# A change to a kernel

A Trainium2 kernel in Tile. Each change is traced through the code before it is run; then its result is given, and at the end why.

## The inputs

From the reference program:

~~~python
D_MODEL = 1024
BATCH = 1
SEQ = 512
DEPTH = 1
ATTN_HEADS = 8
KV_HEADS = 2
HEAD_DIM = 64
Q_PER_KV = ATTN_HEADS // KV_HEADS
ATTN_WIDTH = ATTN_HEADS * HEAD_DIM
KV_WIDTH = KV_HEADS * HEAD_DIM
SSM_WIDTH = D_MODEL - ATTN_WIDTH
SSM_GROUP = 16
SSM_GROUPS = SSM_WIDTH // SSM_GROUP
SSM_STATE = 64
CMP_BLOCK = 32
CMP_STRIDE = 16
CMP_HIDDEN = 256
SEL_BLOCK = 64
SEL_TOPN = 16
WINDOW = 512
Q_BLOCK = 128
FORCE_SCORE = 1.0e4
ROPE_THETA = 10000.0
FFN_DIM = 2816
CONV_WIDTH = 3
NORM_EPS = 1e-6
IN_WIDTH = ATTN_WIDTH + 6 * KV_WIDTH + 3 * ATTN_HEADS + SSM_WIDTH
kernel_name = "hymba_nsa_s5_convffn_layer"
_first_inputs = setup_inputs
_narrow_inputs = setup_inputs
~~~

The reference program's inputs, by name, type and shape:

~~~text
x: float32 [1, 512, 1024]
c: float32 [1, 1024]
norm1_g: float32 [1, 1024]
norm2_g: float32 [1, 1024]
normf_g: float32 [1024]
w_ada: float32 [1, 1024, 6144]
b_ada: float32 [1, 6144]
w_in: float32 [1, 1024, 1816]
pe_k: float32 [1, 32, 64]
pe_v: float32 [1, 32, 64]
w_ck1: float32 [1, 2048, 256]
w_ck2: float32 [1, 256, 64]
w_cv1: float32 [1, 2048, 256]
w_cv2: float32 [1, 256, 64]
lam_re: float32 [1, 32, 64]
lam_im: float32 [1, 32, 64]
log_step: float32 [1, 32]
b_re: float32 [1, 32, 64, 16]
b_im: float32 [1, 32, 64, 16]
c_re: float32 [1, 32, 16, 64]
c_im: float32 [1, 32, 16, 64]
d_skip: float32 [1, 32, 16]
w_glu: float32 [1, 512, 512]
b_glu: float32 [1, 512]
attn_norm_g: float32 [1, 512]
ssm_norm_g: float32 [1, 512]
w_o: float32 [1, 1024, 1024]
w_up: float32 [1, 1024, 5632]
conv_w: float32 [1, 3, 5632]
conv_b: float32 [1, 5632]
w_down: float32 [1, 2816, 1024]
~~~

## The kernel

This version passes the check below. Parts that the changes do not touch are left out, as marked.

~~~python
import math
from types import SimpleNamespace
from contextlib import ExitStack
import concourse.bass as bass
import concourse.tile as tile
from concourse import mybir
from concourse._compat import with_exitstack
F32 = mybir.dt.float32
F32R = mybir.dt.float32r
AF = mybir.ActivationFunctionType
ALU = mybir.AluOpType
PSUM = bass.MemoryType.PSUM
PICK = {'pe_p0': 'P', 'ps_mg10': 'pv', 'ps_mg11': 'pv', 'ps_mg13': 'pv', 'ps_mb0': 'pv', 'ps_mb1': 'pv', 'ps_mb2': 'pv', 'ps_mb3': 'pv', 'ps_mc0': 'pv', 'ps_mc1': 'pv', 'ps_mc2': 'pv', 'ps_mc3': 'pv', 'e_bt11a': 'V', 'e_U001': 'A', 'e_U100': 'V', 'e_U110': 'V', 'e_U111': 'A', 'e_U200': 'V', 'e_U300': 'V', 'e_U301': 'A', 'e_U310': 'V', 'ps_sc030': 'ms', 'ps_p3101': 'ms', 'e_hh0': 'P', 'e_We5': 'V', 'e_Z0': 'V', 'e_mx1': 'V', 'e_sm10100': 'A', 'ps_hid01': 'tr', 'e_W3': 'V', 'ps_up6': 'ms', 'ps_ma0': 'tr', 'e_yh1': 'P', 'xn1': 'pt', 'e_hl1': 'P', 'e_hl0': 'P', 'e_hl2': 'P', 'e_hl3': 'P', 'e_hl4': 'P', 'e_hl5': 'P', 'e_hl6': 'P', 'e_hl7': 'P', 'e_inv2': 'P', 'e_g0': 'P', 'ps_p3111': 'ms', 'e_sm00011': 'V', 'e_mx2': 'V', 'e_mx0': 'P', 'e_mx3': 'V', 'e_h21': 'V', 'ps_up3': 'tr', 'ps_up5': 'tr', 'ps_up7': 'tr', 'e_tl300': 'V', 'e_GT0': 'P', 'e_sm30001': 'V', 'e_ro63': 'P', 'e_ro80': 'P', 'e_ro82': 'P', 'e_ro83': 'P', 'e_XV11': 'V', 'e_Y6': 'V', 'ps_oa3': 'acc', 'e_g7': 'P', 'e_gh7': 'P', 'e_gh3': 'P', 'e_gh5': 'P', 'e_gh6': 'P', 'e_tl311': 'V', 'e_gt21': 'V', 'e_sm20101': 'P', 'ps_h23': 'tr', 'e_kt1': 'V', 'e_sm21001': 'P', 'ps_p0100': 'ms', 'e_os0': 'V', 'ps_W5': 'tr', 'ps_kx3': 'ms', 'e_GT3': 'P', 'ps_mrp0': 'pv', 'e_tl001': 'V', 'e_tl011': 'V', 'e_tl100': 'V', 'e_tl101': 'V', 'e_tl111': 'V', 'e_tl200': 'V', 'e_inv1': 'P', 'e_sm30101': 'P', 'e_inq1': 'P', 'e_inq0': 'P', 'e_inq2': 'P', 'e_inq3': 'P', 'ps_hid10': 'tr', 'e_glu0': 'V', 'e_os3': 'V', 'e_dg0': 'P', 'e_h23': 'V', 'ps_mra1': 'pv', 'ps_eup1': 'pv', 'e_sm21000': 'V', 'e_sm10101': 'V', 'e_XV01': 'P', 'e_Y7': 'V', 'ps_gt21': 'acc', 'e_sm00110': 'V', 'e_kt6': 'V', 'ps_cv': 'ms', 'how_g20': 'VP', 'e_hid01': 'V', 'e_hid11': 'V', 'e_sm30010': 'V', 'tl001': 'sw', 'tl101': 'sw', 'e_sm00111': 'P', 'e_dn0': 'P', 'ps_kx1': 'ms', 'e_E30': 'V', 'e_xT30': 'V', 'e_kt7': 'V', 'ps_ssqa3': 'pv', 'ps_h21': 'tr', 'ps_hid11': 'tr', 'e_kt5': 'V', 'e_dn5': 'P', 'e_h20': 'V', 'ps_h22': 'acc', 'h_ps1010': 'P', 'h_ps2111': 'P', 'h_ink0': 'V', 'h_dn0': 'V', 'h_dn1': 'V', 'e_sm11111': 'P', 'h_h21': 'V', 'h_up20': 'P', 'h_up01': 'V', 'h_up11': 'P', 'h_up30': 'P', 'h_up40': 'V', 'h_up41': 'V', 'ps_mp0': 'acc', 'h_inq3': 'V', 'e_sm21111': 'P', 'ps_xT2': 'ms', 'ps_xT0': 'ms', 'ps_xT1': 'ms', 'ps_xT3': 'ms', 'e_Z1': 'A', 'e_os20': 'V', 'hx3': 'pt', 'e_E20': 'V', 'e_oT101': 'P', 'h_oa1': 'V', 'h_oa3': 'V', 'ps_pc200': 'pv', 'mixa3': 'pt', 'h_dn2': 'V', 'ps_p2112': 'ms', 'h_gh1': 'V', 'e_dn2': 'P', 'e_os11': 'V', 'h_h20': 'V', 'h_yh2': 'V', 'ps_gt20': 'tr', 'e_Wc0': 'V', 'e_sy2': 'V', 'e_Z3': 'A', 'h_gh0': 'V', 'h_gh4': 'V', 'hx2': 'pt', 'h_dn3': 'P', 'e_g1': 'P', 'e_xT21': 'V', 'e_sm20111': 'P', 'e_sm00000': 'A', 'e_sm00101': 'P', 'e_sm01001': 'P', 'e_sm01011': 'P', 'e_sm01100': 'V', 'e_sm01101': 'P', 'e_sm01110': 'V', 'e_sm10000': 'A', 'e_sm10011': 'P', 'e_sm11000': 'V', 'e_sm11101': 'P', 'e_sm20001': 'P', 'e_sm20011': 'P', 'e_sm21011': 'P', 'e_sm21101': 'V', 'e_sm30111': 'P', 'e_sm31111': 'P', 'pe_a1': 'P', 'e_inv0': 'P', 'h_hh6': 'V', 'ps_U0': 'tr', 'e_Y2': 'V', 'e_th101': 'V', 'h_inq1': 'V', 'h_inq0': 'V', 'e_xn0': 'P', 'ps_L2': 'tr', 'e_pt2111': 'P', 'ps_p3102': 'ms', 'e_x3': 'P', 'e_oT011': 'P', 'e_a7': 'P', 'e_pt1010': 'P', 'h_inv2': 'V', 'e_x0': 'P', 'e_kt3': 'V', 'ps_mp1': 'acc', 'h_hh5': 'V', 'e_pt0010': 'P', 'e_rowa1': 'V', 'e_kt2': 'V', 'e_sx1': 'V', 'e_inv3': 'P', 'h_yh3': 'V', 'e_XV00': 'P', 'e_sx3': 'V', 'e_sx0': 'V', 'e_sx2': 'V', 'r_adaa00': 'pt', 'r_adaa11': 'pt', 'r_adaa20': 'pt', 'r_adaa21': 'pt', 'r_adaa31': 'pt', 'r_adap00': 'pt', 'r_adap01': 'pt', 'r_adap10': 'pt', 'r_adap11': 'pt', 'r_adap21': 'pt', 'r_adab00': 'mid', 'r_adac00': 'mid', 'r_adac10': 'mid', 'r_adac11': 'mid', 'r_adac20': 'mid', 'r_adac21': 'mid', 'r_adac30': 'mid', 'r_adac31': 'mid', 'r_adag100': 'mid', 'r_adag101': 'mid', 'ada_g20': 'V', 'r_adag110': 'mid', 'r_adag111': 'mid', 'ada_g21': 'V', 'r_adag120': 'mid', 'r_adag121': 'mid', 'ada_g22': 'V', 'r_adag130': 'mid', 'r_adag131': 'mid', 'ada_g23': 'V', 'e_up181': 'P', 'e_hh5': 'V', 'r_adab11': 'pt', 'e_l4': 'V', 'h_up180': 'P', 'e_ro60': 'P', 'ps_up11': 'ms', 'e_up20': 'P', 'e_ro81': 'P', 'e_gh2': 'P', 'h_gh15': 'V', 'e_gl2': 'V', 'e_Wc3': 'A', 'e_up111': 'P', 'e_oa2': 'V', 'h_up121': 'V', 'e_Wc1': 'A', 'ps_zv0': 'tr', 'e_up51': 'P', 'e_gh20': 'P', 'e_up191': 'P', 'e_os21': 'V', 'h_up140': 'P', 'e_Y1': 'V', 'e_os01': 'V', 'e_U101': 'A', 'e_gh11': 'P', 'e_up100': 'P', 'ada_c2': 'V', 'ps_pc001': 'ms', 'e_hid00': 'V', 'e_gc3': 'V', 'e_up141': 'P', 'e_Wc7': 'A', 'ps_W2': 'tr', 'h_dn12': 'P', 'e_dn20': 'P', 'h_up70': 'P', 'e_xn2': 'P', 'h_up141': 'P', 'h_gh8': 'V', 'e_sm31100': 'V', 'h_dn6': 'P', 'h_up81': 'V', 'e_tl310': 'V', 'e_dn10': 'P', 'ps_up9': 'ms', 'e_up190': 'P', 'e_bt10b': 'V', 'e_x2': 'P', 'h_gh10': 'V', 'h_up21': 'V', 'e_AMz': 'V', 'h_up130': 'V'}
ORDER = """
x3 ident c rows x0 x1 x2 sp bc step vt silu p1 dT pw ri a1 bct0 xn0 xn1 bct1 a0 p0 xn2 ws1 Bb1 ws3 xn3 ws0 z0 z1 z2 z3 a2 p2 a3 ws2 p3 z4 z5
z6 z7 zu Bb2 W W1 W2 W0 W4 W3 U0 U1 cst A4 W6 KS W7 mid X W5 wk1 wk2 U2 wk0 wk3 L1 s2 U3 wv0 L2 wv2 L3 L0 zk1 g11 kx1 wv3 zk0 kx0 zk3 kx3 Ss
b2 zk2 wv1 VC zv1 chain g13 kx2 cw g12 g10 b0 zv0 zv2 VV b1 AM1 AM0 zv3 hid0 hid1 hid2 hid3 comp wq0 wq1 wq3 wq2 zq0 qx0 VV3 zq1 zq3 qx3 zq2
qx2 VV5 qx1 M s3 VV0 s1 VV2 VV1 VV6 b3 s0 S00 O00 XV K2 K0 K1 K3 S01 O01 glu0 glu1 VV4 S02 O02 K4 K5 K6 Y0 VV7 S03 O03 K7 Y1 Y2 ys Y3 yT0
S10 yT1 O10 yh ge0 yT3 ge1 yT2 ge2 S11 ge3 S12 O11 xr gl1 gl3 gl0 gl2 gt1 ssq O12 wos R1 woa S13 O13 S20 O20 S21 O21 S22 O22 S23 O23 R0 R2
R3 F1 F0 S30 O30 S31 O31 S32 S33 O32 O33 F2 N0 N1 F3 N2 N3 eu0 eup0 eu1 eup1 cv
"""
SEEN = {}
def kn(name, *opts):
    if opts:
        SEEN.setdefault(name, opts)
    return PICK.get(name, opts[0] if opts else SEEN[name][0])
D = 1024
S = 512
NT = 4
KO = 8
H = 8
G = 32
PS = 64
C = 16
T = 8
NCH = 64
F = 2816
NP = kn("NP", F // 128)
# ... lines 39 to 45 left out
def tile_layer(ctx: ExitStack, tc: tile.TileContext, i, out: bass.AP):
    nc = tc.nc
    V, A, P, PE = nc.vector, nc.scalar, nc.gpsimd, nc.tensor
    EN = {"V": V, "P": P}
    def cpy(e, dst, src, s=None):
# ... lines 51 to 61 left out
    def bc(ap, *dims):
        return bass.AP(tensor=ap.tensor, offset=ap.offset, ap=[list(ap.ap[0])] + [[s, n] for s, n in dims])
    pp = ctx.enter_context(tc.tile_pool(name="psum", bufs=1, space=PSUM))
    pc = ctx.enter_context(tc.tile_pool(name="const", bufs=1))
    p2 = ctx.enter_context(tc.tile_pool(name="mid", bufs=1))
    p1 = ctx.enter_context(tc.tile_pool(name="mixers", bufs=1))
    NB = {"acc": kn("acc", 3, 4, 2), "tr": kn("tr", 2, 1, 3), "ms": kn("ms", 2, 1, 3)}
    NB["pv"] = 8 - sum(NB.values())
    def psum(key, name, *opts):
        o = kn("ps_" + key, *opts)
        return pp.tile([128, 512], F32, tag=o, name=name, bufs=NB[o])
    def raw(name):
        return pc.tile([128, 1024], F32, tag="raw", name=name, bufs=kn("b_raw", 4, 5, 3))
    def unit(name):
        return pc.tile([128, 2, 1024], F32R, tag="unit", name=name, bufs=kn("b_unit", 4, 3, 5))
    def pt(shape, dt, name):
        return p1.tile(shape, dt, tag="pt", name=name, bufs=kn("b_pt", 4, 5, 3))
    def sw(name):
        return p1.tile([128, 512], F32, tag="sw", name=name, bufs=kn("b_sw", 3, 4, 5))
    def f(ap):
        return ap.bitcast(F32)
    def split(hi, lo, src, eng, he="A"):
        cpy(he, hi, src)
        eng.tensor_tensor(out=lo, in0=src, in1=f(hi), op=ALU.subtract)
    def weights(name, loads, n, mk=None, e="V"):
        r = raw("r" + name)
        for dst, src in loads(r):
            nc.sync.dma_start(dst, src)
        u = (mk or unit)("u" + name)
        split(u[:, 0, :n], u[:, 1, :n], r[:, :n], EN[kn("e_" + name, *("VP" if e == "V" else "PV"))], kn("h_" + name, "A", "V", "P"))
        return u
    def mm3(ps, w, m, start, stop):
# ... lines 94 to 100 stand in the diff
            TASKS[name] = fn
            return fn
        return keep
    def per(name, *indices):
        def keep(fn):
            for n in indices:
                args = n if isinstance(n, tuple) else (n,)
                TASKS[name + "".join(map(str, args))] = lambda args=args: fn(*args)
            return fn
        return keep
    ident = pc.tile([128, 128], F32, name="ident")
# ... lines 112 to 120 left out
    def _():
        nc.sync.dma_start(ident, i["ident"])
    @task("c")
    def _():
        nc.sync.dma_start(cT, i["c"].rearrange("(p k) -> p k", k=KO))
    @task("rows")
    def _():
        v.rows = pt([108, 128], F32, "rows")
        nc.sync.dma_start(v.rows, i["vec"])
    @per("x", 0, 1, 2, 3)
    def _(t):
        nc.sync.dma_start(xt[:, t], x_v[:, t])
    def rsqrt(dst, src, scale, eps, name):
        w = p2.tile([128, 1], F32, tag="rs", name="v" + name, bufs=4)
        V.tensor_scalar(w, src, scale, eps, op0=ALU.mult, op1=ALU.add)
        P.tensor_tensor(out=dst, in0=w, in1=mh, op=ALU.pow)
    def ssq(src, name, junk, e="A"):
# ... lines 138 to 144 left out
    gp = gpt[:, 0:832].rearrange("g (n p) -> g n p", p=PS)
# ... lines 146 to 148 left out
    sp = p2.tile([32, 145], F32, tag="ada", name="sp", bufs=kn("b_ada", 2, 1, 3, 4))
    lr, li, Dr, ls = sp[:, 0:64], sp[:, 64:128], sp[:, 128:144], sp[:, 144:145]
    raws = p2.tile([32, 2, 2, 1024], F32, tag="zu", name="raws")
    scr = p1.tile([128, 4224], F32, tag="ks", name="scr")
    cs = pc.tile([128, KO], F32, name="cs")
    vt = pc.tile([128, 108], F32, name="vt")
    dT = p1.tile([16, G], F32, tag="dT", name="dT")
# ... lines 156 to 158 left out
        (eng or P).tensor_tensor(out=o, in0=a, in1=b, op=op)
    @task("sp")
    def _():
        nc.sync.dma_start(sp, i["ssm"])
    @task("bc")
    def _():
        nc.sync.dma_start(raws, i["bc"].rearrange("g (a b n) -> g a b n", a=2, b=2))
# ... lines 166 to 168 left out
        P.tensor_tensor(out=step, in0=eb, in1=ls, op=ALU.pow)
        V.tensor_scalar(ls, ls, E_REST, 1.0, op0=ALU.mult, op1=ALU.add)
        V.tensor_tensor(out=step, in0=step, in1=ls, op=ALU.mult)
        V.tensor_scalar(mag, lr, step, None, op0=ALU.mult)
        A.activation(mag, mag, AF.Tanh, scale=0.5)
        V.tensor_scalar(nn, mag, -1.0, 1.0, op0=ALU.mult, op1=ALU.add)
        V.reciprocal(nn, nn)
        V.scalar_tensor_tensor(mag, mag, 1.0, nn, op0=ALU.add, op1=ALU.mult)
        V.tensor_scalar(ang, li, step, None, op0=ALU.mult)
        MAGIC = 12582912.0
        V.tensor_scalar(nn, ang, 1.0 / (2 * math.pi), MAGIC, op0=ALU.mult, op1=ALU.add)
        V.tensor_scalar(nn, nn, MAGIC, None, op0=ALU.subtract)
# ... lines 181 to 188 left out
        A.activation(hs, r_, AF.Sin, scale=0.5)
        V.tensor_tensor(out=hs, in0=hs, in1=hs, op=ALU.mult)
        V.tensor_scalar(cs_, hs, -2.0, 1.0, op0=ALU.mult, op1=ALU.add)
    @task("silu")
    def _():
        A.activation(cs, cT, AF.Tanh, scale=0.5)
        V.scalar_tensor_tensor(cs, cs, 1.0, cT, op0=ALU.add, op1=ALU.mult)
        V.tensor_scalar(cs, cs, 0.5, None, op0=ALU.mult)
    bsc = pc.tile([128, 2, KO], F32, name="bsc")
    hb = pc.tile([128, 12], F32, name="hb")
    hg = hb[:, 8:12]
# ... lines 200 to 203 left out
        ps = psum("vt", "vt", "ms", "tr", "pv")
        PE.transpose(ps[:, :108], v.rows, ident[:108, :108])
        V.tensor_copy(vt, ps[:, :108])
        V.tensor_scalar(bsc[:, 0], vcol("b_ada", 8, 8), 1.0, None, op0=ALU.add)
        V.tensor_scalar(bsc[:, 1], vcol("b_ada", 8, 32), 1.0, None, op0=ALU.add)
# ... lines 209 to 212 left out
    def _():
        ps = psum("dT", "dT", "ms", "pv")
        PE.transpose(ps[:16, :32], Dr, ident[:32, :32])
        V.tensor_copy(dT, ps[:16, :32])
# ... lines 217 to 227 left out
        V.tensor_scalar(nr, ar, 1.0, None, op0=ALU.subtract)
# ... lines 229 to 253 left out
    RI = p2.tile([128, 9, 2, G], F32, name="RI")
# ... lines 255 to 257 left out
        ps = psum("ri", "ri", "tr", "ms")
# ... lines 259 to 266 left out
    C1, C2, Bb1 = (p2.tile([128, n, C], F32, tag="bc", name=nm, bufs=3) for nm, n in (("C1", G), ("C2", G), ("Bb1", G + 1)))
    B1, B2, tb = (scr[:, o:o + 512].rearrange("p (g c) -> p g c", c=C) for o in (2048, 2560, 3584))
    Bb2 = p1.tile([128, G, C], F32, tag="sw", name="Bb2", bufs=kn("b_sw", 3, 4, 5))
    @per("bct", 0, 1)
    def _(kind):
        d1, d2, s1, s2 = ((B1, B2, (1, 1), (-1, 1)), (C1, C2, (1, -1), (-1, -1)))[kind]
        ps = psum(f"bt{kind}", f"bt{kind}", "tr", "ms")
# ... lines 274 to 276 left out
        pv = ps.rearrange("p (c g) -> p g c", c=C)
# ... lines 278 to 281 left out
    def powers(dst, X1, X2, g0, ng, tau0, nt, tmp, eng):
        for op0, X, x, o in ((0, X1, 0, dst), (1, X2, 1, tmp)):
            r = bc(RI[:, tau0, x, g0], (1, ng), (64, nt), (0, C))
            w = bc(X[:, g0, 0], (C, ng), (0, nt), (1, C))
            eng.tensor_tensor(out=o, in0=r, in1=w, op=ALU.mult)
        eng.tensor_tensor(out=dst, in0=dst, in1=tmp, op=ALU.add)
# ... lines 288 to 299 left out
        for hf in range(2):
# ... lines 301 to 303 left out
        ps = psum("m" + name, "m" + name, "ms", "pv", "tr", "acc")
        row = p2.tile([128, 256], F32, tag="ada", name="row" + name, bufs=kn("b_ada", 2, 1, 3, 4))
# ... lines 306 to 313 left out
        for hf in range(2):
# ... lines 315 to 320 left out
        row, ps = ada_sums(n0, name, ada_raw)
# ... lines 322 to 326 left out
        V.tensor_tensor(out=mod[:, 0, js], in0=ps, in1=bsc[:, bi, js], op=ALU.add)
        V.tensor_tensor(out=mod[:, 0, js], in0=mod[:, 0, js], in1=vcol(norm, 8)[:, js], op=ALU.mult)
    def plus_b(dst, jj, ps, n0):
        V.tensor_tensor(out=dst[:, 2 * jj:2 * jj + 2], in0=ps, in1=vcol("b_ada", 2, n0 // 128 + 2 * jj), op=ALU.add)
    @per("a", 0, 1, 2, 3)
    def _(jj):
        scales(mod1, jj, ada_cols(1024 + jj * 256, f"a{jj}"), "norm1_g", 0)
    @per("p", 0, 1, 2, 3)
    def _(jj):
        plus_b(mod1[:, 1], jj, ada_cols(jj * 256, f"p{jj}"), 0)
    @per("b", 0, 1, 2, 3)
    def _(jj):
        scales(mod2, jj, ada_cols(4096 + jj * 256, f"b{jj}"), "norm2_g", 1)
    @per("s", 0, 1, 2, 3)
    def _(jj):
        plus_b(mod2[:, 1], jj, ada_cols(3072 + jj * 256, f"c{jj}"), 3072)
    @per("g1", 0, 1, 2, 3)
    def _(jj):
# ... lines 345 to 351 stand in the diff
                PE.matmul(ps[:, k * 128:(k + 1) * 128], bc(gate[:, hf * 4 + k:hf * 4 + k + 1], (0, 128)), ident, start=True, stop=True)
            cpy(kn(f"e_gt1{hf}", "A", "V"), v.gt1[:, 0, hf * 512:(hf + 1) * 512], ps)
    def win_unit(c0, n, kk, name):
        o = c0 * D + kk * 256 * n
        src = bass.AP(tensor=i["w_in"].tensor, offset=i["w_in"].offset + o, ap=[[2 * n, 128], [1, 2 * n]])
        v.us[name, kk] = weights(f"in{name}{kk}", lambda r: [(r[:, :2 * n], src)], 2 * n)
# ... lines 358 to 368 left out
        for hf in range(2):
# ... lines 370 to 374 left out
    def _(kk):
        win_unit(0, 512, kk, "s")
    @per("wk", 0, 1, 2, 3)
    def _(kk):
        win_unit(512, 512, kk, "k")
    @per("wv", 0, 1, 2, 3)
    def _(kk):
        win_unit(1024, 280, kk, "v")
    @per("wq", 0, 1, 2, 3)
    def _(kk):
        win_unit(1304, 512, kk, "q")
# ... lines 386 to 388 left out
    def _():
        be = EN[kn("e_Bb1", "P", "V")]
        P.memset(Bb1[:, G], 0.0)
        Bb1g = Bb1[:, 0:G]
        be.tensor_tensor(out=Bb1g, in0=B1, in1=gb(Ff[:, 0]), op=ALU.mult)
        be.tensor_tensor(out=tb, in0=B2, in1=gb(Ff[:, 1]), op=ALU.mult)
        be.tensor_tensor(out=Bb1g, in0=Bb1g, in1=tb, op=ALU.add)
    @task("Bb2")
    def _():
        be = EN[kn("e_Bb2", "P", "V")]
        be.tensor_tensor(out=Bb2, in0=B2, in1=gb(Ff[:, 0]), op=ALU.mult)
        be.tensor_tensor(out=tb, in0=B1, in1=gb(Ff[:, 1]), op=ALU.mult)
        be.tensor_tensor(out=Bb2, in0=Bb2, in1=tb, op=ALU.subtract)
    JS = [2, 3, 0, 1, 4, 5, 6, 7] if kn("js", "0", "1") == "1" else list(range(KO))
    @per("z", *range(KO))
    def _(n):
# ... lines 405 to 408 left out
        tmp = scr[:, (j % 4) * 512:(j % 4 + 1) * 512]
# ... lines 410 to 414 left out
        split(hh[:, j], hl[:, j], tmp, EN[kn(f"e_hl{j}", "V", "P")], kn(f"h_hh{j}", "A", "V", "P"))
        for sp_ in range(4):
            w = [bc(x[:, j, sp_:sp_ + 1], (4, 128)) for x in (hh, hl)]
            m = [u[:, x, e * 512:(e + 1) * 512] for x in range(2)]
            mm3h(v.zs[sp_], w, m, n == 0, n == KO - 1)
# ... lines 420 to 430 stand in the diff
    def _():
        v.W = p2.tile([128, G, 128], F32, tag="wv", name="W")
        v.scv = p2.tile([128, 2, 2, 4, T, C], F32, tag="x", name="scv")
    @per("W", *range(8))
    def _(gq):
        v.nw = getattr(v, "nw", 0) + 1
        wb, wt = v.scv[:, v.nw % 2, 0], v.scv[:, v.nw % 2, 1]
        we = kn(f"e_W{gq}", "P", "V")
        cpy(kn(f"e_Wc{gq}", "P", "A", "V"), wb[:, :, 0], Bb1[:, gq * 4:gq * 4 + 4])
# ... lines 440 to 453 stand in the diff
                dst = v.U[(1 - sh) * 64:(2 - sh) * 64, q * 8:q * 8 + 8].rearrange("p (e g) k -> p e g k", g=2)[:, :, g2]
                cpy(kn(f"e_U{q}{g2}{sh}", "AV"[sh], "VA"[sh]), dst, pv[g2 * 64:g2 * 64 + 64, :, :, sh])
    @task("A4")
    def _():
        v.A4 = p1.tile([128, 8, 2, 2, 16], F32, tag="oT", name="A4", bufs=kn("b_oT", 3, 4, 2))
        cp = p1.tile([128, 2, 8, 16], F32, tag="sw", name="cp", bufs=kn("b_sw", 3, 4, 5))
        ct_ = p1.tile([128, 2, 4, 16], F32, tag="sw", name="ct", bufs=kn("b_sw", 3, 4, 5))
# ... lines 461 to 480 left out
    cst = pc.tile([128, 768], F32, name="cst")
# ... lines 482 to 484 left out
    def _():
        nc.sync.dma_start(cst, i["cst"])
# ... lines 487 to 497 left out
        V.tensor_tensor(out=ta[:, 0], in0=z, in1=c_, op=ALU.mult)
        V.scalar_tensor_tensor(ta[:, 1, :, 0], z[:, :, 1], -1.0, s_, op0=ALU.mult, op1=ALU.mult)
        V.tensor_tensor(out=ta[:, 1, :, 1], in0=z[:, :, 0], in1=s_, op=ALU.mult)
        i0 = bc(ta[:, 0], (64, blocks), (0, 2), (1, 64))
        i1 = bc(ta[:, 1], (64, blocks), (0, 2), (1, 64))
        EN[kn(f"e_ro{blocks}{t}", "V", "P")].tensor_tensor(out=dst, in0=i0, in1=i1, op=ALU.add)
    @task("KS")
    def _():
        v.KS = p1.tile([128, 2, 2, 1056], F32R, tag="ks", name="KS")
    @task("mid")
    def _():
        v.mid = p1.tile([128, 4096], F32, tag="q", name="mid")
    @task("X")
    def _():
        v.X = p2.tile([128, NCH, 2, 16], F32, tag="x", name="X")
        P.memset(v.X[:, 0], 0.0)
    @per("L", 0, 1, 2, 3)
    def _(q):
        ps = psum(f"L{q}", f"L{q}", "ms", "tr")
        for e in range(8):
            PE.matmul(ps[:, e * 64:(e + 1) * 64], v.W[:, q * 8 + e], v.U[:, q * 8 + e], start=True, stop=True)
        gh, g0 = divmod(q * 8, 16)
# ... lines 520 to 526 stand in the diff
        ps = psum(f"zk{t}", f"zk{t}", "acc", "ms", "tr")
        zmm(ps, "k", 512, t)
        ko = pt([128, 8, 2, 64], F32, f"ko{t}")
        rope(ps, 6, 2, t, ko[:, 2:8])
        cpy(kn(f"e_ko{t}", "A", "V"), ko[:, 0:2], bc(ps[:, 0:1], (64, 2), (0, 2), (1, 64)))
# ... lines 532 to 534 left out
    def _(t):
# ... lines 536 to 539 left out
        src = px.rearrange("p (b g n) -> p b g n", b=2, g=2)
# ... lines 541 to 543 left out
        py = psum(f"ky{t}", f"ky{t}", "tr", "ms")
        for n, b in enumerate((4, 5, 0, 1)):
            PE.transpose(py[:, n * 128:(n + 1) * 128], ko[:, b].rearrange("p a d -> p (a d)"), ident)
        pv = py.rearrange("p (a n e) -> p a n e", a=4, e=2)
        for e in range(2):
            hs_ = slice(e * 64, e * 64 + 64)
            cpy(kn(f"e_E{t}{e}", "A", "V"), v.E[hs_, :, :, t * 64:(t + 1) * 64].rearrange("p a g n -> p (a g) n"), pv[hs_, :, :, e])
    @per("zv", 0, 1, 2, 3)
    def _(t):
# ... lines 553 to 559 stand in the diff
    def madd(dst, m, src, nb, name, eng):
        pr = p1.tile([128, nb, 2, 2, 16], F32, tag="sw", name="pr" + name, bufs=kn("b_sw", 3, 4, 5))
        ad = p1.tile([128, nb, 2, 16], F32, tag="sw", name="ad" + name, bufs=kn("b_sw", 3, 4, 5))
        eng.tensor_tensor(out=pr.rearrange("p b o i g -> p b o (i g)"), in0=bc(v.A4[:, m, 0, 0, 0:1], (0, nb), (32, 2), (1, 32)),
# ... lines 564 to 567 left out
    def _():
        X = v.X
        Xb = X.rearrange("p (b i) r g -> p i b (r g)", i=8)
        for k in range(1, 8):
            madd(Xb[:, k], 0, (X[:, k - 1, 0, 0:1], 256), 8, f"l{k}", EN[kn(f"e_l{k}", "P", "V")])
        cy = v.zu[:, 0, 1024:1248].rearrange("p (b n) -> p b n", n=32)
        P.tensor_copy(cy, Xb[:, 7, 0:7])
        for k in range(1, 7):
# ... lines 576 to 585 stand in the diff
        v.cw = pt([128, 1024], F32, "cw")
        v.w2k = v.cw[:, 0:256].rearrange("p (k x n) -> p k x n", k=2, x=2)
        v.w2v = v.cw[:, 256:384].rearrange("p (k n) -> p k n", k=2)
# ... lines 589 to 592 left out
    def _(kind):
        if not hasattr(v, "AM"):
            v.AM = v.mid[:, 2048:4096].rearrange("p (a m g n) -> p a m g n", a=2, m=16, g=2)
            EN[kn("e_AMz", "P", "V")].memset(v.AM[:, :, :, :, 31], 0.0)
        ev = bc(v.E[:, kind, 0, 0:1], (1, 16), (256, 2), (8, 31))
        pv = bc(vcol(("pe_k", "pe_v")[kind], 16), (1, 16), (0, 2), (0, 31))
        EN[kn(f"e_AM{kind}", "V", "P")].tensor_tensor(out=v.AM[:, kind, :, :, 0:31], in0=ev, in1=pv, op=ALU.add)
# ... lines 600 to 613 left out
    def _():
# ... lines 615 to 623 left out
        po = psum("co0", "co0", "acc", "pv", "ms", "tr")
        for k in range(2):
            PE.matmul(po[:, :64], v.w2k[:, k].rearrange("p x n -> p (x n)"), hT[:, k, 0:64], start=k == 0, stop=k == 1)
        src = po[:, :64].rearrange("p (g n) -> p g n", g=2)[:, :, 0:31]
        KS = v.KS
        A.activation(KS[:, :, 0, 0:31], src, AF.Copy, scale=0.5)
        V.scalar_tensor_tensor(KS[:, :, 1, 0:31], src, 0.5, f(KS)[:, :, 0, 0:31], op0=ALU.mult, op1=ALU.subtract)
        po = psum("co1", "co1", "acc", "pv", "ms", "tr")
        for g in range(2):
            for k in range(2):
                for e in range(2):
                    PE.matmul(po[32 * e:32 * e + 32, g * 64:(g + 1) * 64], hT[:, k, 64 + g * 32:96 + g * 32], v.w2v[:, k],
                              start=k == 0, stop=k == 1, tile_position=(0, 32 * e))
# ... lines 637 to 644 stand in the diff
            v.QS, v.qo = p1.tile([128, H, S], F32R, tag="q", name="QS"), {}
        ps = psum(f"zq{t}", f"zq{t}", "acc", "ms", "tr")
        zmm(ps, "q", 512, t)
        v.qo[t] = pt([128, 8, 2, 64], F32, f"qo{t}")
        rope(ps, 8, 0, t, v.qo[t])
    @per("qx", 0, 1, 2, 3)
    def _(t):
        for hf in range(2):
# ... lines 653 to 655 left out
            pv = px.rearrange("p (h n) -> p h n", h=4)
# ... lines 657 to 665 left out
    def _():
        v.Ss = p2.tile([128, 2, 2, 2, 512], F32, tag="h1", name="Ss")
        v.nu, v.ui = 0, {}
    @per("S", *((qt, u) for qt in range(NT) for u in range(4)))
    def _(qt, u):
        nk = 128 * (qt + 1)
        qs = slice(qt * 128, (qt + 1) * 128)
        g, hp = divmod(u, 2)
        un = f"{qt}{g}{hp}"
# ... lines 675 to 679 left out
        for e in range(2):
# ... lines 681 to 684 left out
            for b, k0, nch in banks:
# ... lines 686 to 696 left out
                for br in range(2):
                    base = (32 if b == 0 else 0) + br * 128
                    src = bc(ps[:, base:base + 1], (256, nch), (1, 128))
# ... lines 700 to 712 left out
        V.tensor_tensor(out=sm, in0=sm, in1=GT[:, qt, 4 * g + 2 * hp:4 * g + 2 * hp + 2], op=ALU.mult)
        V.tensor_tensor(out=sc, in0=sc, in1=bc(sm[:, 0, 0:1], (3, 2), (0, 32)), op=ALU.mult)
        for e in range(2):
# ... lines 716 to 779 stand in the diff
        qs = slice(qt * 128, (qt + 1) * 128)
        h2 = v.h2
        if h2[0] is None:
            h2[:] = [p2.tile([128, KO, S], F32R, tag="h0", name="h2h"), p2.tile([128, KO, S], F32R, tag="zu", name="h2l")]
# ... lines 784 to 788 left out
        for hf in range(2):
            ps = psum(f"h2{qt}", f"h2{qt}{hf}", "ms", "acc", "tr")
            for k in range(4):
# ... lines 792 to 796 left out
                else:
                    A.activation(hx[:, kk], ps[:, k * 128:(k + 1) * 128], AF.Identity, bias=mod2[:, 1, kk:kk + 1],
                                 scale=mod2[:, 0, kk:kk + 1])
        split(h2[0][:, :, qs], h2[1][:, :, qs], hx, EN[kn(f"e_h2{qt}", "P", "V")], kn(f"h_h2{qt}", "A", "V", "P"))
# ... lines 801 to 807 stand in the diff
    @per("VV", *range(8))
    def _(gq):
        wt = p1.tile([128, 4, T, C], F32, tag="sw", name=f"vw{gq}", bufs=kn("b_sw", 3, 4, 5))
        powers(v.VV[:, gq * 4:gq * 4 + 4], C1, C2, gq * 4, 4, 1, T, wt, EN[kn(f"e_VV{gq}", "V", "P")])
    @task("XV")
    def _():
        v.XV = v.zu[:, 0].rearrange("p (g k) -> p g k", k=NCH)
        for gh in range(2):
            for x in range(2):
                cpy(kn(f"e_XV{gh}{x}", "A", "V", "P"), v.XV[x * 64:(x + 1) * 64, gh * 16:gh * 16 + 16],
                   v.X[gh * 64:(gh + 1) * 64, :, x].rearrange("p k g -> p g k"))
        v.Y2 = p2.tile([128, T, 16, C], F32, tag="x", name="Y2")
    @per("K", *range(8))
# ... lines 821 to 839 stand in the diff
        for e in range(4):
            for n in range(2):
                for hf in range(2):
                    g = hf * 16 + gq * 4 + e
# ... lines 844 to 848 left out
    def _(kk):
        wg_v = i["w_glu"].rearrange("(k p) n -> p k n", p=128)
        v.us["g", kk] = weights(f"glu{kk}", lambda r: [(r.rearrange("p (k n) -> p k n", k=2), wg_v[:, 2 * kk:2 * kk + 2])], 1024, e="P")
    @task("ys")
    def _():
        v.ys = p2.tile([128, 2, NT, S], F32, tag="zu", name="ys")
        v.yy, v.sqs = v.ys[:, 0], v.ys[:, 1]
        v.mixs = p2.tile([128, 2, NT, S], F32R, tag="h0", name="mixs")
    @per("yT", 0, 1, 2, 3)
    def _(ct):
        gh, hf = divmod(ct, 2)
        hs_ = slice(gh * 64, gh * 64 + 64)
        ps = psum(f"yT{ct}", f"yT{ct}", "ms", "tr", "acc")
# ... lines 862 to 865 left out
    def _():
        v.yh = p2.tile([128, 2, NT, S], F32R, tag="wv", name="yh")
    @per("ge", 0, 1, 2, 3)
    def _(ct):
        ga = raw(f"ga{ct}").rearrange("p (x n) -> p x n", x=2)
        gelu2(nc, v.yy[:, ct], v.yy[:, ct], ga[:, 0], ga[:, 1], V, EN[kn(f"e_gl{ct}", "P", "V")])
        split(v.yh[:, 0, ct], v.yh[:, 1, ct], v.yy[:, ct], EN[kn(f"e_yh{ct}", "V", "P")], kn(f"h_yh{ct}", "A", "V", "P"))
# ... lines 873 to 884 left out
    def _():
        v.xr = p2.tile([128, NT, D], F32, tag="wv", name="xr")
        for t in range(NT):
            nc.sync.dma_start(v.xr[:, t], x_v[:, t])
# ... lines 889 to 911 left out
    def _():
        v.us_s = [weights(f"os{k}", lambda r, k=k: [(r, wo_v[:, 4 + k])], 1024, e="P") for k in range(4)]
    @task("woa")
    def _():
        v.us_a = [weights(f"oa{k}", lambda r, k=k: [(r, wo_v[:, k])], 1024, e="P") for k in range(4)]
    @per("R", 0, 1, 2, 3)
    def _(t):
        residual(v.us_s, lambda x, k: v.mixs[:, x, k, t * 128:(t + 1) * 128], t, r_s[:, t:t + 1], "s")
# ... lines 920 to 927 left out
    def _(j):
        eu = p1.tile([128, 2, 2, 1024], F32R, tag=("q", "ks")[j], name=f"eu{j}")
        eu_ = iter((eu[:, 0], eu[:, 1]))
        v.early_us.append(up_weights(j, lambda n: next(eu_)))
    v.early = {}
    @per("eup", 0, 1)
    def _(j):
        for s in range(2):
            v.early[j, s] = psum(f"eup{2 * j + s}", f"eup{2 * j + s}", "acc", "ms", "tr", "pv")
            up(v.early[j, s], v.early_us[j], s, slice(0, 384))
# ... lines 938 to 959 left out
    def g_tiles(tag, n, name, **kw):
        g_ = p1.tile([128, n, S], F32, tag=tag, name=name, **kw)
        return [g_[:, e] for e in range(n)]
    for j in range(NP):
        if j >= 2:
            us = up_weights(j, unit)
        cvt = []
        for s in range(2):
# ... lines 968 to 973 left out
            c_ = s * NP + j
            u_ = us4[:, 2 * (j % 2) + s]
            A.activation(u_, ps, AF.Identity, bias=cv[:, 3, c_:c_ + 1], scale=cv[:, 2, c_:c_ + 1])
            for d in (1, 2):
# ... lines 978 to 985 stand in the diff
        if j in (6, 9, 12, 15):
            gate2(j // 3 - 2)
    nf = p2.tile([128, D], F32, tag="zu", name="nf")
    nc.sync.dma_start(nf, bass.AP(tensor=i["normf_g"].tensor, offset=i["normf_g"].offset, ap=[[0, 128], [1, D]]))
# ... lines 990 to 1095 left out
~~~

## The check

Each version is built for the chip and then run in the instruction-level simulator with its race detector on. The run must end, and the outputs must be finite and agree with the reference within bounds. A version can fail by a data race, a semaphore race, a deadlock, NaN or inf, wrong values, a read of memory that it has not written, or a refusal by the build. The simulator fills memory that was never written with NaN and refuses most reads of bytes that still belong to an earlier tile. Tile gives a tile its slot at its first write; tiles of one tag take their slots in the order in which the code first writes them, while other ready work may be reordered; a deadlock over slots is found when the kernel is built.

## Change 1, to the kernel above

~~~diff
--- before.py
+++ after.py
@@ -94,7 +94,7 @@
         PE.matmul(ps, w[0], m[0], start=start, stop=False)
         PE.matmul(ps, w[0], m[1], start=False, stop=False)
         PE.matmul(ps, w[1], m[0], start=False, stop=stop)
-    v = SimpleNamespace(h2=[None, None], oT={}, us={}, zs=None)
+    v = SimpleNamespace(h2=[None, None], us={}, zs=None, kz=None)
     TASKS = {}
     def task(name):
         def keep(fn):
@@ -345,7 +345,7 @@
         plus_b(gate, jj, ada_cols(2048 + jj * 256, f"g1{jj}"), 2048)
     @task("gt1")
     def _():
-        v.gt1 = p2.tile([128, 2, D], F32, tag="x", name="gt1")
+        v.gt1 = p2.tile([128, 1, D], F32, tag="x", name="gt1")
         for hf in range(2):
             ps = psum(f"gt1{hf}", f"gt1{hf}", "ms", "acc", "tr", "pv")
             for k in range(4):
@@ -420,11 +420,11 @@
     @task("zu")
     def _():
         v.zu = p2.tile([128, 2, 2048], F32, tag="zu", name="zu")
-        v.Z2 = v.zu[:, 0].rearrange("p (g r c) -> p g r c", r=4, c=C)
+        v.Z2 = v.zu[:, 0].rearrange("p (g c r) -> p g c r", r=4, c=C)
         for sp_ in range(4):
             n = 32 // len(v.zs[sp_])
             for e, z in enumerate(v.zs[sp_]):
-                cpy(kn(f"e_Z{sp_}", "AV"[sp_ % 2], "VA"[sp_ % 2]), v.Z2[:, e * n:(e + 1) * n, 3 - sp_], z.rearrange("p (g c) -> p g c", c=C))
+                cpy(kn(f"e_Z{sp_}", "AV"[sp_ % 2], "VA"[sp_ % 2]), v.Z2[:, e * n:(e + 1) * n, :, 3 - sp_], z.rearrange("p (g c) -> p g c", c=C))
         v.U = v.zu[:, 1].rearrange("p (g k) -> p g k", k=NCH)
         v.E = v.zu[:, 0, 0:1024].rearrange("p (a g n) -> p a g n", a=2, g=2)
     @task("W")
@@ -440,14 +440,14 @@
         powers(wb[:, :, 1:], Bb1, Bb2, gq * 4, 4, 1, T - 1, wt[:, :, 1:], EN[we])
         ps = psum(f"W{gq}", f"W{gq}", "ms", "tr")
         for g in range(4):
-            PE.transpose(ps[:, g * 128:(g + 1) * 128], wb[:, g].rearrange("p t c -> p (t c)"), ident)
+            PE.transpose(ps[:, g * 128:(g + 1) * 128], bc(wb[:, g, 0, 0:1], (64, 2), (1, C), (C, 4)), ident)
         cpy(kn(f"e_We{gq}", "A", "V"), v.W[:, gq * 4:gq * 4 + 4], ps.rearrange("p (g n) -> p g n", g=4))
     @per("U", 0, 1, 2, 3)
     def _(q):
         ps = psum(f"U{q}", f"U{q}", "ms", "tr")
         for e in range(4):
             g = q * 8 + e * 2
-            PE.transpose(ps[:, e * 128:(e + 1) * 128], v.Z2[:, g:g + 2].rearrange("p g r c -> p (g r c)"), ident)
+            PE.transpose(ps[:, e * 128:(e + 1) * 128], v.Z2[:, g:g + 2].rearrange("p g c r -> p (g c r)"), ident)
         pv = ps.rearrange("p (e k s) -> p e k s", e=4, s=2)
         for g2 in range(2):
             for sh in range(2):
@@ -520,7 +520,7 @@
         pv = ps.rearrange("p (g k) -> p k g", k=NCH)
         for x in range(2):
             cpy(kn(f"e_L{q}{x}", "A", "V"), v.X[gh * 64:(gh + 1) * 64, 1:, x, g0:g0 + 8], pv[x * 64:(x + 1) * 64, 0:NCH - 1])
-    VT = p1.tile([128, NT, 2, 2, 128], F32R, tag="vt", name="VT")
+    VT = p1.tile([128, NT, 2, 2, 64], F32, tag="vt", name="VT")
     GT = pc.tile([128, NT, H, 3], F32, name="GT")
     @per("zk", 0, 1, 2, 3)
     def _(t):
@@ -553,7 +553,7 @@
         ps = psum(f"zv{t}", f"zv{t}", "acc", "ms", "tr")
         zmm(ps, "v", 280, t)
         src = ps[:, 0:256].rearrange("p (b g d) -> p b g d", b=2, g=2)
-        split(VT[:, t, :, :, 0:64], VT[:, t, :, :, 64:128], src, V)
+        cpy(kn(f"e_VT{t}", "A", "V"), VT[:, t], src)
         gv = GT[:, t].rearrange("p h b -> p (h b)")
         A.activation(gv, ps[:, 256:280], AF.Tanh, scale=0.5)
         EN[kn(f"e_GT{t}", "V", "P")].tensor_scalar(gv, gv, 0.5, 0.5, op0=ALU.mult, op1=ALU.add)
@@ -576,10 +576,10 @@
             madd(cy[:, k:k + 1], 7, (cy[:, k - 1, 0:1], 32), 1, f"c{k}", EN[kn("e_c", "P", "V")])
         for k in range(8):
             madd(Xb[:, k, 1:], k, (cy[:, 0, 0:1], 32), 7, f"a{k}", EN[kn(f"e_a{k}", "PV"[k % 2], "VP"[k % 2])])
-    VC = p1.tile([128, 2, 2, 128], F32R, tag="vc", name="VC")
+    VC = p1.tile([128, 2, 2, 64], F32, tag="vc", name="VC")
     @task("VC")
     def _():
-        EN[kn("e_VC", "V", "P")].memset(f(VC), 0.0)
+        EN[kn("e_VC", "V", "P")].memset(VC, 0.0)
     @task("cw")
     def _():
         V.memset(f(v.KS)[:, :, :, 0:32], 0.0)
@@ -637,8 +637,7 @@
         for e in range(2):
             rows = slice(e * 32, e * 32 + 32)
             src = po[rows, :128].rearrange("p (g n) -> p g n", g=2)
-            A.activation(VC[rows, :, e, 0:64], src, AF.Copy, scale=0.5)
-            V.scalar_tensor_tensor(VC[rows, :, e, 64:128], src, 0.5, f(VC)[rows, :, e, 0:64], op0=ALU.mult, op1=ALU.subtract)
+            cpy(kn(f"e_VC{e}", "A", "V"), VC[rows, :, e], src, 0.5)
     @per("zq", 0, 1, 2, 3)
     def _(t):
         if not hasattr(v, "QS"):
@@ -716,64 +715,59 @@
             for br in range(2):
                 ap = v.Ss[:, ui, e, br, :nk]
                 cpy(kn(f"e_sm{un}{e}{br}", "PA"[br], "AP"[br], "V"), ap, ap, sm[:, e, 1 + br:2 + br])
+    v.po, v.oT, v.no, v.pT = {}, {}, {}, None
+    def half_pt(n, name):
+        if v.pT is None:
+            v.pT = pt([128, 2, 512], F32, name)
+            return v.pT[:, 0, :n]
+        p, v.pT = v.pT[:, 1, :n], None
+        return p
     @per("O", *((qt, u) for qt in range(NT) for u in range(4)))
     def _(qt, u):
         g, hp = divmod(u, 2)
         un = f"{qt}{g}{hp}"
         ui = v.ui[qt, u]
-        if qt not in v.oT:
-            v.oT[qt] = (v.gt1[:, 1, :512].rearrange("p (c n) -> p c n", c=4) if qt == 3 else
-                        p1.tile([128, 4, 128], F32, tag="oT", name=f"oT{qt}", bufs=kn("b_oT", 3, 4, 2)))
-        oT = v.oT[qt]
-        po = psum("pv", f"pv{un}", "pv")
-        pc_ = psum(f"pc{un}", f"pc{un}", "tr", "pv", "ms")
+        if qt not in v.po:
+            v.po[qt] = psum(f"po{qt}", f"po{qt}", "pv", "ms", "acc")
+        c = slice(u * 128, (u + 1) * 128)
+        def half(e):
+            return v.po[qt][e * 64:(e + 1) * 64, c]
+        pc_ = psum(f"pc{un}", f"pc{un}", "tr", "ms", "acc")
         PE.transpose(pc_[:, :128], scz[ui], ident)
-        pz = pt([128, 2, 128], F32R, f"pz{un}")
-        split(pz[:, 0], pz[:, 1], pc_[:, :128], V)
+        pz = (p2.tile([128, 256], F32, tag="ada", name=f"pz{un}", bufs=kn("b_ada", 2, 1, 3, 4)) if kn(f"pz{un}", "ada", "sw") == "ada" else sw(f"pz{un}"))[:, :128]
+        cpy(kn(f"e_pz{un}", "A", "V"), pz, pc_[:, :128])
         for kc in range(qt + 1):
-            pc_ = psum(f"p{un}{kc}", f"p{un}{kc}", "tr", "ms")
+            pc_ = psum(f"p{un}{kc}", f"p{un}{kc}", "tr", "ms", "acc")
             for br in range(2):
                 for e in range(2):
                     o = (br * 2 + e) * 128
                     PE.transpose(pc_[:, o:o + 128], v.Ss[:, ui, e, br, kc * 128:(kc + 1) * 128], ident)
-            pT = pt([128, 2, 512], F32R, f"pt{un}{kc}")
-            if kn(f"e_pt{un}{kc}", "V", "P") == "P":
-                ps_ = sw(f"ps{un}{kc}")
-                cpy(kn(f"e_ps{un}{kc}", "A", "V"), ps_, pc_)
-                split(pT[:, 0], pT[:, 1], ps_, P, kn(f"h_ps{un}{kc}", "A", "P"))
-            else:
-                split(pT[:, 0], pT[:, 1], pc_, V)
+            pT = half_pt(512, f"pt{un}{kc}")
+            cpy(kn(f"e_pT{un}{kc}", "AV"[kc % 2], "VA"[kc % 2]), pT, pc_)
             for br in range(2):
-                for x in range(2):
-                    PE.matmul(po[:, :256], VT[:, kc, br, g], pT[:, x, br * 256:(br + 1) * 256],
-                              start=kc == 0 and br == 0 and x == 0, stop=kc == qt > 0 and br == 1 and x == 1)
+                for e in range(2):
+                    o = (br * 2 + e) * 128
+                    PE.matmul(half(e), VT[:, kc, br, g], pT[:, o:o + 128], start=kc == 0 and br == 0, stop=kc == qt > 0 and br == 1)
             if kc == 0:
                 for e in range(2):
-                    for x in range(2):
-                        PE.matmul(po[:, e * 128:(e + 1) * 128], VC[:, g, e], pz[:, x], start=False,
-                                  stop=qt == 0 and e == 1 and x == 1)
-        tl = (p2.tile([128, 256], F32, tag="ada", name=f"tl{un}", bufs=kn("b_ada", 2, 1, 3, 4)) if kn(f"tl{un}", "ada", "sw") == "ada" else sw(f"tl{un}"))[:64, :256]
-        cpy(kn(f"e_tl{un}", "A", "V"), tl, po[64:128, :256])
-        eo, hi_ = V, po[0:64, :256]
-        if kn(f"e_oT{un}", "V", "P") == "P":
-            eo, hi_ = P, sw(f"th{un}")[:64, :256]
-            cpy(kn(f"e_th{un}", "A", "V"), hi_, po[0:64, :256])
-        for e in range(2):
-            eo.tensor_tensor(out=oT[e * 64:(e + 1) * 64, 2 * g + hp], in0=hi_[:, e * 128:(e + 1) * 128],
-                             in1=tl[:, e * 128:(e + 1) * 128], op=ALU.add)
+                    PE.matmul(half(e), VC[:, g, e], pz, start=False, stop=qt == 0)
+        v.no[qt] = v.no.get(qt, 0) + 1
+        if v.no[qt] == 4:
+            v.oT[qt] = p1.tile([128, 4, 128], F32, tag="oT", name=f"oT{qt}", bufs=kn("b_oT", 3, 4, 2))
+            cpy(kn(f"e_oT{qt}", "A", "V"), v.oT[qt].rearrange("p c n -> p (c n)"), v.po[qt])
     @per("F", 0, 1, 2, 3)
     def _(qt):
-        oT = v.oT[qt]
+        po = v.oT[qt]
+        mixa = pc.tile([128, 2, 4, 128], F32R, tag="raw", name=f"mixa{qt}", bufs=kn("b_raw")) if kn(f"mixa{qt}", "raw", "pt") == "raw" else pt([128, 2, 4, 128], F32R, f"mixa{qt}")
         sqa = sw(f"sqa{qt}").rearrange("p (c n) -> p c n", c=4)
-        A.activation(sqa, oT, AF.Square)
-        pq = psum(f"ssqa{qt}", f"ssqa{qt}", "ms", "pv", "acc", "tr")
+        A.activation(sqa, po, AF.Square)
+        for ct in range(4):
+            cpy(kn(f"e_mh{qt}{ct}", "A", "V"), mixa[:, 0, ct], po[:, ct], hg[:, ct:ct + 1])
+            V.scalar_tensor_tensor(mixa[:, 1, ct], po[:, ct], hg[:, ct:ct + 1], f(mixa)[:, 0, ct], op0=ALU.mult, op1=ALU.subtract)
+        pq = psum(f"ssqa{qt}", f"ssqa{qt}", "ms", "acc", "tr")
         for ct in range(4):
             PE.matmul(pq[:, 0:1], sqa[:, ct], ones[:, :1], start=ct == 0, stop=ct == 3)
         rsqrt(r_a[:, qt:qt + 1], pq[:, 0:1], 1.0 / 512, EPS, f"a{qt}")
-        mixa = pc.tile([128, 2, 4, 128], F32R, tag="raw", name=f"mixa{qt}", bufs=kn("b_raw")) if kn(f"mixa{qt}", "raw", "pt") == "raw" else pt([128, 2, 4, 128], F32R, f"mixa{qt}")
-        for ct in range(4):
-            A.activation(mixa[:, 0, ct], oT[:, ct], AF.Copy, scale=hg[:, ct:ct + 1])
-            V.scalar_tensor_tensor(mixa[:, 1, ct], oT[:, ct], hg[:, ct:ct + 1], f(mixa)[:, 0, ct], op0=ALU.mult, op1=ALU.subtract)
         residual(v.us_a, lambda x, k: mixa[:, x, k], qt, r_a[:, qt:qt + 1], "a")
     @per("N", 0, 1, 2, 3)
     def _(qt):
@@ -801,7 +795,6 @@
     @task("M")
     def _():
         v.M = p2.tile([128, G, T, C], F32, tag="h0", name="M")
-        P.memset(v.M, 0.0)
     @task("VV")
     def _():
         v.VV = p2.tile([128, G, T, C], F32, tag="wv", name="VV")
@@ -821,19 +814,29 @@
     def _(gq):
         gs = slice(gq * 4, gq * 4 + 4)
         ps = psum(f"K{gq}", f"K{gq}", "ms", "tr")
-        for n, (o, w) in enumerate(((0, C), (C, 112))):
+        for n, o, w in ((1, C, 112), (0, 0, C)):
             for g in range(4):
                 g_ = gq * 4 + g
                 m = v.VV[:, g_, 0:T - 1].rearrange("p t c -> p (t c)") if n else C1[:, g_]
-                PE.matmul(ps[32 * g:32 * g + 32, o:o + w], Bb1[:, g_:g_ + 2].rearrange("p g c -> p (g c)"), m, start=True, stop=True,
+                PE.matmul(ps[32 * g:32 * g + 32, o:o + w], Bb1[:, g_:g_ + 2].rearrange("p g c -> p (g c)"), m, start=True, stop=n == 1,
                           tile_position=(0, 32 * g))
-        kt = p1.tile([16, 4, T, C], F32, tag="sw", name=f"kt{gq}", bufs=kn("b_sw", 3, 4, 5))
+        dg = p1.tile([16, 4, C], F32, tag="dg", name=f"dg{gq}", bufs=2)
+        EN[kn(f"e_dg{gq}", "V", "P")].tensor_tensor(out=dg, in0=bc(ident[:16, 0:1], (0, 4), (1, C)), in1=bc(dT[:, gq * 4:gq * 4 + 1], (1, 4), (0, C)), op=ALU.mult)
         for g in range(4):
-            row = ps[32 * g:32 * g + C]
-            V.scalar_tensor_tensor(kt[:, g, 0], ident[:C, 0:C], dT[:, gq * 4 + g:gq * 4 + g + 1], row[:, 0:C], op0=ALU.mult, op1=ALU.add)
-            cpy("AV"[g % 2], kt[:, g, 1:].rearrange("p t c -> p (t c)"), row[:, C:128])
-        for r in range(T):
-            nc.sync.dma_start(v.M[r * C:(r + 1) * C, gs, T - 1 - r:], kt[:, :, 0:r + 1])
+            PE.matmul(ps[32 * g:32 * g + 32, 0:C], ident[0:C, 0:32], dg[:, g], start=False, stop=True, tile_position=(0, 32 * g))
+        if gq % 2 == 0 or v.kz is None:
+            v.kz = sw(f"kz{gq}")[:, :480].rearrange("p (a n) -> p a n", a=2)
+            EN[kn(f"e_kz{gq}", "P", "V")].memset(v.kz[:, :, 0:112], 0.0)
+            v.nk = 0
+        kz = v.kz[:, v.nk]
+        v.nk += 1
+        if v.nk == 2:
+            v.kz = None
+        cpy(kn(f"e_kt{gq}", "A", "V"), kz[:, 112:240], ps[:, :128])
+        for g in range(4):
+            for hf in range(2):
+                o = kz[32 * g:32 * g + C, hf * 64:hf * 64 + 1]
+                nc.sync.dma_start(v.M[hf * 64:hf * 64 + 64, gq * 4 + g].rearrange("p t c -> p (t c)"), bc(o, (C, 4), (1, 128)))
     @per("Y", 0, 1, 2, 3)
     def _(gq):
         ps = psum(f"y{gq}", f"y{gq}", "ms", "acc", "tr")
@@ -978,8 +981,10 @@
                 V.scalar_tensor_tensor(u_[:, d:], ps[:, :S - d], cv[:, 2 - d, c_:c_ + 1], u_[:, d:], op0=ALU.mult, op1=ALU.add)
             cvt.append(u_)
         if len(gs) <= j:
-            gs += (g_tiles("pt", 2, f"gp{j}", bufs=kn("b_pt")) if j < 2 * kn("b_pt") else g_tiles("q", 8, "gq") if j < 2 * kn("b_pt") + 8 else
-                   g_tiles("ks", min(8, NP - j), "gk") if j < 2 * kn("b_pt") + 16 else g_tiles("oT", 1, f"go{j}", bufs=kn("b_oT")))
+            m = NP - j
+            gs += (g_tiles("pt", 2, f"gp{j}", bufs=kn("b_pt")) if j < 2 * kn("b_pt") else g_tiles("q", min(8, m), "gq") if j < 2 * kn("b_pt") + 8 else
+                   g_tiles("ks", min(8, m), "gk") if j < 2 * kn("b_pt") + 16 else
+                   g_tiles("oT", 1, f"go{j}", bufs=kn("b_oT")))
         g_ = gs[j]
         A.activation(cvt[0], cvt[0], AF.Silu)
         EN[kn(f"e_g{j}", "V", "P")].tensor_tensor(out=g_, in0=cvt[0], in1=cvt[1], op=ALU.mult)
~~~

### Trace

1. Hunks in order.
   - `v` gains `kz` and loses `oT`, which is redefined later.
   - `gt1` (tag "x") shrinks to one plane.
   - `Z2` becomes (g c r), and the `W` and `U` transposes change to match.
   - `VT` and `VC` become F32 with 64 columns.
   - `O` accumulates into one bank `po[qt]`, uses half "pt" tiles, takes `pz` from "ada", and copies to `oT` once.
   - `F` is reordered.
   - `M` loses its memset.
   - `K` adds the D term by matmul, pads in `kz` (tag "sw"), adds tag "dg", and expands by DMA.
   - `gs` is clamped by `NP - j`.

2. Do `U` and `W` agree on contraction order? `v.Z2[:, g:g+2]` flattened (g c r) puts a value at partition g2*64 + c*4 + r. `W` reads `bc(wb[:, g, 0, 0:1], (64, 2), (1, C), (C, 4))`, so column a*64 + c*4 + r takes offset a*64 + c + 16r, which is tau = 4a + r. `U` places sh=1 in rows 0-63 and sh=0 in 64-127, as before. The orders match. The transposed operand has three free dims of 2*16*4 = 128 elements on one partition axis, within the four-dim operand format. Whether the builder accepts that shape unflattened is not shown.

3. Does `M` use the same row order, and is every byte written? The old code put row block tau, column block t, to K[t-(7-tau)], and zero below. The new source starts at hf*64 + 16r = 16*tau and takes 128 elements.
   - tau=0: columns 0..127, so t=0..6 read the zeros 0..111 and t=7 reads K[0] at 112.
   - tau=3: start 48, so t=4 reads 112.
   - tau=7: start 112, ending at 239, inside the 240-wide half.
   Destination rows hf*64 + c*4 + r follow the source order c, r, element. Two DMAs per group times 32 groups cover all of `M`, so the removed memset leaves no hole.

4. Is that DMA legal? The source steps partitions only in dim 0 (16 of them) and its later dims stay in one row. The destination has 64 partitions in dim 0. The Trainium skill's DMA page warns against a later dim that steps partitions, and neither side does so. The views are [16,4,128] and [64,128] with 8192 elements each. Acceptance of unequal views rests on the builder, so some risk stays.

5. Does the D term accumulate? The order is n=1 into columns 16..127 with start for four quadrants, then n=0 into 0..15 with `stop=n == 1` false, then `ident[0:C, 0:32]` by `dg[:, g]` with start=False. The skill's PSUM page says a first matmul clears bits over bank and quadrant, not data. The n=0 start therefore leaves the n=1 values, and nothing clears between n=0 and the D matmul. The reversed loop is what keeps this right. The product is diag(D) in rows 0..15 and zero in 16..31. `dg[c,g,c']` = ident[c,c'] * dT[c,g] is correct. Each matmul gives 32 rows, so `ps[:, :128]` is fully written before the copy. For g_=31, `Bb1[:, 31:33]` uses column G, which is memset.

6. `kz` reuse follows ORDER K2 K0 K1 K3 K4 K5 K6 K7. K2 takes a new tile half 0. K0 is even and takes a new tile, and K1 takes its half 1. K3 sees None and takes a new tile. K4 is new with K5 in its second half, and K6 is new with K7 in its second half. `v.nk` never reaches 2 as an index. The memset covers columns 0..111 of both halves before any DMA. K6's tile stays held across VV7, S03 and O03, occupying one of three "sw" slots. `vw7` needs one, and O03's `pz` defaults to "ada". S03's lines are partly left out. K7 asks for no new "sw" tile, so no printed cycle forms.

7. Can `po[qt]` lose a partial sum? Unit u writes columns u*128..+127, with e=0 in quadrants 0-1 and e=1 in quadrants 2-3. For qt=0 the sequence is start at br=0, add br=1, then `VC` with stop. For qt=2 it is start at kc=0, br=0, then `VC`, then kc=1 and 2, with stop at kc=2, br=1. For qt=3 the stop is at kc=3. The next unit's start clears bits of finished columns only, and their data stays. Would a reorder put unit 1's start inside unit 0? kc=0 copies go to A and kc=1 copies to V, so readiness can invert. The matmuls share one tile and bank, and Tile gives two TensorE accesses there queue order, which keeps code order.

8. Does the single "pv" bank deadlock? NB["pv"] = 8-3-2-2 = 1. `po[qt]` holds it from the first unit until the fourth unit's copy. PICK sends `ps_pc200` to "pv" too. In O20 that transpose is written first, copied to `pz` and released; only then is `po[2]` first written. `po[1]` was copied out after O13, which precedes O20. `ps_ssqa3` in F3 comes after O33. The g1, b and s picks on "pv" precede O00, and eup1 follows O33. The residual's tag for R1, between O12 and O13, is left out; O13 requests no new "pv" tile.

9. The half "pt" tile: O00 leaves a half for O01, and O02 for O03. At qt=1 each unit uses two halves. At qt=2 O20 uses three and O21 closes the fourth, with O22 and O23 alike. qt=3 is even. One of four slots is held across at most K2, K0, K1, K3 and S01, where no printed line takes a "pt" tile. Each half is copied before its matmul.

10. Layout of output: old `oT[e*64.., 2*g+hp]` equals rows e*64 and columns u*128. All 512 columns and both halves are written before `cpy(..., v.po[qt])`. The copy engine defaults to A; the PICK keys `e_oT101` and `e_oT011` no longer match. New PSUM copies (`e_kt`, `e_VT`, `e_VC`, `e_pz`, `e_pT`, `e_oT`) resolve to A or V, never P. `e_dg0` is P but reads SBUF only.

11. `oT` tag has three slots. oT0, oT1 and oT2 fill them after A4 dies, and oT3 comes after F1 and F0. It closes. `VC` rows 0-63 are written per e over a full memset, so each lhsT is defined. F32 operands on both sides replace the split pairs, so precision is not reduced to one rounded part. `mixa` in F is written by A then V per ct, from SBUF, before `residual`.

12. The e=1 matmul writes at partition 64 with no `tile_position`, while the 32-wide cases give one. M=64 at start 64 is a legal column position by the skill's TensorE page; the printed lines do not show whether the builder derives it.

13. Space: `VT` falls from 8192 to 4096 bytes per partition and `VC` from 2048 to 1024. "dg" adds 512 bytes. `gt1` shrinks inside its tag. For `gs`, NP=22 gives 8 "pt", 8 "q" and 6 "ks", as before.

14. No step found a certain fault. The remaining doubts are builder acceptance of the unflattened transpose, the DMA views and the implied tile position. The riskiest new access is the shared `po[qt]` bank with repeated starts, closed by finished columns keeping their data and queue order within the bank. The forecast is a pass, with a build refusal as the main alternative.

Verdict before the run: it passes the check (chance of passing: 72 in 100).

### Result

The version was refused by the build.

~~~text
AssertionError: matmul: the stationary operand (lhsT) lowers to [[2048, 128], [64, 2], [1, 16], [16, 4]], which must be a [K, M] pattern with exactly one free dimension (got 4 dims including the partition dim); slice or rearrange lhsT so its free dims merge (the compiler back end: "RHS AP can only have one free dimension")
  line 1098, in kernel: tile_layer(tc, aps, out)
  line 951, in tile_layer: TASKS.pop(name)()
  line 108, in <lambda>: TASKS[name + "".join(map(str, args))] = lambda args=args: fn(*args)
  line 443, in _: PE.transpose(ps[:, g * 128:(g + 1) * 128], bc(wb[:, g, 0, 0:1], (64, 2), (1, C), (C, 4)), ident)
~~~

## Trying a fix

The refused line is the `W` transpose. Its stationary operand lowers to `[[2048, 128], [64, 2], [1, 16], [16, 4]]`: 128 partitions of `v.scv`, 2*2*4*8*16 = 2048 elements apart, then three free dims from `bc`. Steps 64, 1 and 16 cannot merge, and the message allows one free dimension. Step 2 of the trace took the four-dim operand format as enough and left the builder's answer open. The old flat `(t c)` view had one run; the change replaced it with the order c, r that `Z2`, `U` and `M` now share. A repair must lay those 128 columns out contiguously before the transpose. `wt` is scratch, dead once `powers` has added it, so one permuting copy into it suffices and keeps the new order. The other new printed stationary operands each have one free run.

~~~diff
--- before.py
+++ after.py
@@ -439,7 +439,9 @@
         cpy(kn(f"e_Wc{gq}", "P", "A", "V"), wb[:, :, 0], Bb1[:, gq * 4:gq * 4 + 4])
         powers(wb[:, :, 1:], Bb1, Bb2, gq * 4, 4, 1, T - 1, wt[:, :, 1:], EN[we])
+        wz = wt.rearrange("p g t c -> p (g t c)")
+        cpy(kn(f"e_Wz{gq}", "V", "A", "P"), wz.rearrange("p (x c r) -> p x c r", c=C, r=4), bc(wb[:, 0, 0, 0:1], (64, 8), (1, C), (C, 4)))
         ps = psum(f"W{gq}", f"W{gq}", "ms", "tr")
         for g in range(4):
-            PE.transpose(ps[:, g * 128:(g + 1) * 128], bc(wb[:, g, 0, 0:1], (64, 2), (1, C), (C, 4)), ident)
+            PE.transpose(ps[:, g * 128:(g + 1) * 128], wz[:, g * 128:(g + 1) * 128], ident)
         cpy(kn(f"e_We{gq}", "A", "V"), v.W[:, gq * 4:gq * 4 + 4], ps.rearrange("p (g n) -> p g n", g=4))
     @per("U", 0, 1, 2, 3)
~~~

The copy moves 8*16*4 = 512 elements, all of `wt`, so each transpose reads 128 contiguous, written columns in the order a, c, r that `U` uses. It needs no new tile, and Tile orders it after the add in `powers` and before the next use of that half of `scv`. What may show next is a build refusal that the first one hid: the `M` DMA's views [16, 4, 128] and [64, 128], or the missing `tile_position` in `O`. Chance of passing: 62 in 100.

The patched version passed the check.

The pass confirms that the refusal is cured: `wz` hands the transpose a legal operand in the order `U` uses. It adds one `V` copy to each of the eight `W` tasks and gives up only the direct permuted read of `wb`. The `M` DMA views and the implied tile position built as well. The patched version was not run on a chip. A contiguous run is one way to meet the rule, not the only one: the message asks for one free dimension, so columns at one even step would do, and the try's "must lay those 128 columns out contiguously" is too strict.

## Why change 1 failed

The rule comes from the message: a matmul's stationary operand must be a `[K, M]` pattern with exactly one free dimension. Neighbouring dims with counts above 1, as the three here, merge only when the outer step equals the inner step times the inner count. The passing kernel was protected by `wb[:, g].rearrange("p t c -> p (t c)")`: with T and C innermost, 16 = 1*16, one run of 128.

On a chip. The build refuses this version, so no program exists and nothing reaches a chip.

The trace in hindsight. Step 2 went wrong in calling the operand "within the four-dim operand format". That borrows the general operand limit for a stationary operand, which the build limits further. It left acceptance "not shown", and step 14 kept it only as a doubt, although the stride test could be made from the printed shapes. The same diff re-laid `Z2` so that `"p g c r -> p (g c r)"` stays one run; the `W` line alone used a hand-built permutation.

Step 9 is also inexact. The half left by O02 waits for O03 across K4, K5, K6, Y0, VV7 and S03, and the first wait also spans XV, so "at most K2, K0, K1, K3 and S01" is false. No printed line there takes a "pt" tile.

The refusal left the doubts of steps 4 and 12 open, since it came at a `W` task. The patched version keeps those lines and passed, so the builder accepts both the unequal `M` views and the matmul at partition 64 without `tile_position`. Steps 3, 5 and 7 hold, and the patched version's values rest on them.

To carry over. When a change hands a transpose or matmul a new view as its stationary operand, write its free dims as step and count, and check that each outer step equals the inner step times the inner count, so that one free dimension remains.
